# A change to a kernel

A Trainium2 kernel in raw Bass. Each change is traced through the code before it is run; then its result is given, and at the end why.

## The inputs

From the reference program:

~~~python
D_MODEL = 1024
BATCH = 1
SEQ = 1024
DEPTH = 2
N_A = DEPTH // 2
N_B = DEPTH - N_A
D_RNN = D_MODEL
LRU_BLOCK_W = 256
LRU_BLOCKS = D_RNN // LRU_BLOCK_W
CONV_W = 4
LRU_C = 8.0
N_HEADS = 16
HEAD_DIM = D_MODEL // N_HEADS
Q_BLOCK = 128
D_FF = ((8 * D_MODEL + 3 * 256 - 1) // (3 * 256)) * 256
EPS = 1e-6
kernel_name = "hawk_fox_yoco_hybrid"
_drawn_inputs = setup_inputs
def setup_inputs(seed: int = 0) -> dict:
    key = jax.random.key(seed)
    ks = jax.random.split(key, 20)
    f32 = jnp.float32
    nrm = lambda k, shape, fan_in: jax.random.normal(k, shape, f32) * (fan_in ** -0.5)
    gain = lambda k, shape: 1.0 + 0.01 * jax.random.normal(k, shape, f32)
    x = jax.random.normal(ks[0], (BATCH, SEQ, D_MODEL), f32)
    norm_mix = gain(ks[1], (DEPTH, D_MODEL))
    norm_ffn = gain(ks[2], (DEPTH, D_MODEL))
    w_ffn_in = nrm(ks[3], (DEPTH, D_MODEL, 2 * D_FF), D_MODEL)
    w_ffn_out = nrm(ks[4], (DEPTH, D_FF, D_MODEL), D_FF)
    w_rec_in = nrm(ks[5], (N_A, D_MODEL, 2 * D_RNN), D_MODEL)
    conv_w = nrm(ks[6], (N_A, CONV_W, D_RNN), CONV_W)
    conv_b = 0.01 * jax.random.normal(ks[7], (N_A, D_RNN), f32)
    w_lru_gates = nrm(ks[8], (N_A, LRU_BLOCKS, LRU_BLOCK_W, 2 * LRU_BLOCK_W), LRU_BLOCK_W)
    b_lru_gates = 0.01 * jax.random.normal(ks[9], (N_A, LRU_BLOCKS, 2 * LRU_BLOCK_W), f32)
    u = jax.random.uniform(ks[10], (N_A, D_RNN), f32, 0.9, 0.999)
    s = u ** (1.0 / LRU_C)
    lru_param = jnp.log(s) - jnp.log1p(-s)
    w_rec_out = nrm(ks[11], (N_A, D_RNN, D_MODEL), D_RNN)
    norm_kv = gain(ks[12], (D_MODEL,))
    w_kvf = nrm(ks[13], (D_MODEL, 2 * D_MODEL + N_HEADS), D_MODEL)
    b_forget = jnp.linspace(1.0, 5.0, N_HEADS, dtype=f32) + 0.1 * jax.random.normal(ks[14], (N_HEADS,), f32)
    w_q = nrm(ks[15], (N_B, D_MODEL, D_MODEL), D_MODEL)
    w_o = nrm(ks[16], (N_B, D_MODEL, D_MODEL), D_MODEL)
    norm_final = gain(ks[17], (D_MODEL,))
    return {"x": x, "norm_mix": norm_mix, "norm_ffn": norm_ffn, "w_ffn_in": w_ffn_in,
            "w_ffn_out": w_ffn_out, "w_rec_in": w_rec_in, "conv_w": conv_w, "conv_b": conv_b,
            "w_lru_gates": w_lru_gates, "b_lru_gates": b_lru_gates, "lru_param": lru_param,
            "w_rec_out": w_rec_out, "norm_kv": norm_kv, "w_kvf": w_kvf, "b_forget": b_forget,
            "w_q": w_q, "w_o": w_o, "norm_final": norm_final}
def setup_inputs(seed=0):
    import zlib
    import numpy as np
    out = dict(_drawn_inputs(seed))
    spreads = {}
    factors = {'norm_mix': 8.0,
     'norm_ffn': 17.058,
     'b_lru_gates': 8.0,
     'norm_kv': 101.22,
     'norm_final': 189.783,
     'conv_b': 3.266}
    for name, (base, spread) in spreads.items():
        noise = np.random.default_rng([zlib.crc32(name.encode()), seed]).standard_normal(out[name].shape)
        drawn = base * np.exp(spread * noise) if base else spread * noise
        out[name] = __import__('jax').numpy.asarray(drawn.astype(out[name].dtype))
    for name, factor in factors.items():
        out[name] = (out[name] * factor).astype(out[name].dtype)
    return out
~~~

## The kernel

This version passes the check below. Parts that the changes do not touch are left out, as marked.

~~~python
import concourse.bass as bass
from concourse import mybir
from contextlib import ExitStack
F32 = mybir.dt.float32
F32R = mybir.dt.float32r
BF16 = mybir.dt.bfloat16
ALU = mybir.AluOpType
ACT = mybir.ActivationFunctionType
AX = mybir.AxisListType
P = 128
BANK = 512
EPS = 1e-6
LRU_C = 8.0
NEG = -1e30
TINY = 1e-34
class Turns:
    def __init__(self, slots):
        self.total = [0] * slots
        self.segments = {}
    def plan(self, name, order, iters=1, first=0, stride=1):
        assert all(order.count(s) % stride == 0 for s in order)
        self.segments[name] = (list(self.total), order, first, stride)
        for s in order:
            self.total[s] += iters
        return self
    def use(self, name, j, i=0):
        base, order, first, stride = self.segments[name]
        s = order[j]
        per = order.count(s) // stride
# ... lines 30 to 39 stand in the diff
         (4, "T0"): ("Q", 0, 2), (4, "S0"): ("Q", 2, 4), (4, "T1"): ("Q", 4, 6), (4, "S1"): ("Q", 6, 8),
         (7, "T1"): ("nextV", 0, 8)}
LO_AT = {(0, "T2"): ("K", 0, 2), (0, "N0"): ("K", 2, 4), (0, "T3"): ("K", 4, 6), (0, "N1"): ("K", 6, 8),
         (4, "T2"): ("Q", 0, 2), (4, "N0"): ("Q", 2, 4), (4, "T3"): ("Q", 4, 6), (4, "N1"): ("Q", 6, 8),
         (7, "T1"): ("nextV", 0, 8)}
def pair_steps(with_w, with_p):
    steps = [(-1, s) for s in PAIR_START.split()]
    units = 2 * len(RANGE_ORDER)
    for u in range(units):
        for s in UNIT_STEPS[RANGE_ORDER[u % len(RANGE_ORDER)]].split():
            if u == 0 and s == "O" or u == units - 1 and s[0] in "SN":
                continue
            steps.append((u, s))
    steps.append((units, "O"))
    return [x for x in steps if (x[1] not in "aw" or with_w) and (x[1] != "p" or with_p)]
def hawk_fox_yoco(nc, x, norm_mix, norm_ffn, w_ffn_in, w_ffn_out, w_rec_in, conv_w, conv_b,
                  w_lru_gates, b_lru_gates, lru_param, w_rec_out, norm_kv, w_kvf, b_forget,
                  w_q, w_o, norm_final, out):
    S, D = x.shape[1], x.shape[2]
    KT = D // P
    FF = w_ffn_out.shape[1]
    GROUPS = FF // (2 * P)
    BLOCKS, LW = w_lru_gates.shape[1], w_lru_gates.shape[2]
    TAPS = conv_w.shape[1]
    HEADS = w_kvf.shape[1] - 2 * D
    HD = D // HEADS
    PAIRS = HEADS * HD // P
    QB = S // P
    RANGES = QB // 2
    UNITS = 2 * RANGES
    assert KT == 8 and S == 2 * BANK and LW == 2 * P and HD == 64 and FF % (2 * P) == 0
    V_MIX, V_FFN, V_KV, V_FINAL = 0, 2 * KT, 4 * KT, 5 * KT
    V_CONVB, V_LRU, V_CONVW, V_GATEB = 6 * KT, 7 * KT, 8 * KT, (8 + TAPS) * KT
    V_ALL = V_GATEB + BLOCKS * 2 * LW // P
    GATE_SLOT = 3
    pieces = Turns(4)
    pieces.plan("recA", [0, 1, 2, 0]).plan("recL", [1, 2, 0, 1, 2, 0], BLOCKS - 1, 1).plan("recE", [1, 2])
    pieces.plan("gates", [3], BLOCKS)
    for f in range(2):
        pieces.plan(f"ffn{f}A", [0, 1, 2, 0]).plan(f"ffn{f}L", [1, 2, 0, 1, 2, 0], GROUPS - 1, 1)
        pieces.plan(f"ffn{f}E", [1, 2])
        if f == 0:
            pieces.plan("forget", [3])
            pieces.plan("attA", [0, 1, 0, 0, 0]).plan("attL", [1, 0, 1, 1, 0, 1, 0, 0], (PAIRS - 2) // 2, 1, 2)
            pieces.plan("attZ", [1, 0]).plan("attE", [1])
    tiles = Turns(4)
    OUT_STAT = [0, 1, 2, 0, 1, 2, 0, 1, 3]
    tiles.plan("vec", [3]).plan("start", OUT_STAT)
    tiles.plan("recA", [0, 1, 2, 3] * 2).plan("recL", [0, 1, 2, 3] * 4, BLOCKS - 1, 1).plan("recE", OUT_STAT)
    for f in range(2):
        tiles.plan(f"ffn{f}A", [0, 1, 2, 3]).plan(f"ffn{f}L", [0, 1, 2, 3] * 3, GROUPS - 1, 1)
        tiles.plan(f"ffn{f}E", OUT_STAT)
        if f == 0:
            tiles.plan("forget", [3])
            tiles.plan("att", [1, 0] * QB + [2], PAIRS).plan("attE", OUT_STAT)
    tiles.plan("final", [0, 1, 2, 3] * 2)
    IN_FFN = [4 * BLOCKS, 4 * (BLOCKS + GROUPS)]
    OUT_FFN, OUT_ATT = [8 * BLOCKS, 8 * (BLOCKS + GROUPS + 1)], 8 * (BLOCKS + GROUPS)
    STAT = {"start": 0, "recE": 1, "ffn0E": 2, "attE": 3, "ffn1E": 4}
    LRU_STEPS, FORGET_STEPS = 16, 16
    T_PAIR = RANGES * (RANGES + 1)
    with ExitStack() as life:
        def sb(name, shape, dt, at=life):
            return at.enter_context(nc.sbuf_tensor(name, shape, dt))
        def sem(name):
            return life.enter_context(nc.semaphore(name))
        resid = sb("resid", [P, KT, S], F32)
        xh = sb("xh", [P, KT, S], F32R)
        xl = sb("xl", [P, KT, S], F32R)
        rstd = sb("rstd", [P, S], F32)
        raw = [sb(f"raw{s}", [P, 1024], F32) for s in range(2)]
# ... lines 111 to 120 left out
        with ExitStack() as att:
# ... lines 122 to 128 left out
            oh = sb("oh", [P, S], F32R, att)
# ... lines 130 to 132 left out
            o_tmp = sb("o_tmp", [P, S], F32, att)
# ... lines 134 to 175 left out
        v_filled = sem("v_filled")
# ... lines 177 to 223 left out
        o_added = sem("o_added")
        oh_ready = sem("oh_ready")
# ... lines 226 to 240 left out
        def ffn_piece(f, kind, g):
            what, j = kind[0], int(kind[1])
            if what == "O":
                return rows(w_ffn_out[f], g * (2 * P), j * BANK, BANK)
            return cols(w_ffn_in[f], g * (2 * P) + (j * P + (FF if what == "U" else 0)))
        def att_piece(kind, i):
            if kind == "O":
                return w_o[0][bass.ds(i * P, P), :]
            return cols(w_q[0] if kind == "Q" else w_kvf, i * P + (D if kind == "V" else 0))
# ... lines 250 to 253 left out
        GAIN = {"rec": V_MIX, "ffn0": V_FFN, "ffn1": V_FFN + KT, "K": V_KV, "V": V_KV, "Q": V_MIX + KT}
# ... lines 255 to 263 left out
        def att_free(kind, i):
            return {"V": (w_filled, i * 16 - 16), "O": (kq_filled, i * 4 + 4),
                    "K": (v_filled, i * 2 + 2), "Q": (kq_filled, i * 4 + 6)}[kind]
        FFN_START = [
            [(out_filled, 8 * (BLOCKS - 1)), (out_filled, 8 * BLOCKS - 4), (out_filled, 8 * BLOCKS),
             (in_filled, IN_FFN[0] + 1)],
            [(w_filled, 16 * (PAIRS - 1)), (out_filled, OUT_FFN[1]), (out_filled, OUT_FFN[1]),
# ... lines 271 to 274 left out
        def att_uses(i, loop=None, d=0):
            if loop is None and d == 0:
                return {"V": pieces.use("attA", 2), "K": pieces.use("attA", 3), "Q": pieces.use("attA", 4),
                        "nextV": pieces.use("attL", 0, 1), "nextO": pieces.use("attL", 1, 1)}
            if loop is None:
                return {"V": pieces.use("attZ", 0), "O": pieces.use("attZ", 1), "nextO": pieces.use("attE", 0)}
            at, nxt = 4 * d, (4, loop) if d == 0 else (0, loop + 2)
            return {"V": pieces.use("attL", at, loop), "O": pieces.use("attL", at + 1, loop),
                    "K": pieces.use("attL", at + 2, loop), "Q": pieces.use("attL", at + 3, loop),
                    "nextV": pieces.use("attL", *nxt), "nextO": pieces.use("attL", nxt[0] + 1, nxt[1])}
# ... lines 285 to 288 left out
        def s_tile(i, u, half):
            return tiles.use("att", 2 * u + half, i)
        def f_before(i):
            return i * 22 - 12 if not isinstance(i, int) or i > 0 else 4
        def kq_count(i, j, half):
            return i * 4 + (2 * j + half + 1)
        def tiles_before(u):
            return sum(range_of(v) + 1 for v in range(u))
        def pt_used_at(i, t):
            u = max(v for v in range(UNITS) if tiles_before(v) <= t)
            if t - tiles_before(u) == range_of(u):
                return o_filled, i * UNITS + (u + 1)
            return pt_used, i * (T_PAIR - UNITS) + (t + 1 - u)
# ... lines 302 to 305 left out
        def _(sp):
# ... lines 307 to 340 left out
            def load_ffn(f):
# ... lines 342 to 345 left out
                with sp.Fori(1, GROUPS) as g:
                    for j, kind in enumerate(("G0", "O0", "O1", "U0", "G1", "U1")):
                        is_out = kind[0] == "O"
# ... lines 349 to 357 left out
            for j, (kind, i) in enumerate((("K", 0), ("Q", 0), ("V", 0), ("K", 1), ("Q", 1))):
                load(pieces.use("attA", j), att_piece(kind, i))
            with sp.Fori(1, PAIRS - 2, 2) as i:
                for d in range(2):
                    for j, (kind, ahead) in enumerate((("V", 0), ("O", -1), ("K", 1), ("Q", 1))):
                        load(pieces.use("attL", 4 * d + j, i), att_piece(kind, i + (d + ahead)), 1 if kind == "O" else KT)
            load(pieces.use("attZ", 0), att_piece("V", PAIRS - 1))
            load(pieces.use("attZ", 1), att_piece("O", PAIRS - 2), 1)
            load(pieces.use("attE", 0), att_piece("O", PAIRS - 1), 1)
# ... lines 367 to 373 left out
        def _(pool):
# ... lines 375 to 390 left out
            with pool.Fori(0, PAIRS) as i:
                pool.wait_ge(oh_ready, i + 1)
                pool.tensor_tensor(ol[:, :], o_tmp[:, :], oh[:, :].bitcast(F32), ALU.subtract).then_inc(ol_ready, 1)
        @block.tensor
        def _(pe):
# ... lines 396 to 504 left out
            def projection_part(acc, piece, half, k, filled=kq_filled):
# ... lines 506 to 509 left out
                h = halves[half]
# ... lines 511 to 514 left out
            def output_part(acc, piece, m, half):
                slot, _ = piece
                w_hi, w_lo = stationary(slot, 0, m, BANK)
                h = halves[half]
                for p, (w, v) in enumerate(((w_hi, oh), (w_hi, ol), (w_lo, oh))):
                    last = pe.matmul(acc, w, v[:, h], start=(p == 0), stop=(p == 2))
                last.then_inc(w_filled, 1)
            def scores(i, u, half):
                j, n = u // RANGES, 2 * range_of(u) + half
                acc = claim(s_tile(i, u, half))
# ... lines 525 to 552 left out
            def values(i, u, m):
                j, r, t = u // RANGES, range_of(u), tiles_before(u) + m
                if m == 0:
                    pe.wait_ge(o_added, i * UNITS + u)
# ... lines 557 to 564 left out
            def pair(i, uses, with_w=True, with_p=True):
                w = p = f = 0
                read = {"a": f_before(i) - 1, "f": f_before(i)}
                for u, step in pair_steps(with_w, with_p):
                    m = int(step[1]) if len(step) > 1 else 0
                    if step in "AB":
                        half, bank = ("AB".index(step), "af"["AB".index(step)])
                        pe.wait_ge(f_drained, read[bank])
                        for k in range(KT):
                            projection_part(f_bank(step), uses["V"], half, k, v_filled)
                        f += 1
                        read[bank] = f_before(i) + f
                        if half == 0:
# ... lines 578 to 595 left out
                    elif step in "aw":
                        bank = "a" if step == "a" else "f"
                        if w == 0:
                            slot, n = uses["O"]
# ... lines 600 to 604 left out
                        output_part(f_bank(step), uses["O"], w // 2, w % 2)
                        w, f = w + 1, f + 1
                        read[bank] = f_before(i) + f
                    elif step == "p":
# ... lines 609 to 612 left out
                        projection_part(f_ps, uses["K" if p < 2 * KT else "Q"], p // KT % 2, p % KT)
                        p += 1
            def wo_tile(piece, tile, m):
# ... lines 616 to 618 left out
                split_product(acc, [(wh[slot][:, m * P:(m + 1) * P], wl[slot][:, m * P:(m + 1) * P],
                                     oh[:, :], ol[:, :])]).then_inc(out_filled, 1)
            pe.wait_ge(drained[3], tiles.use("forget", 0)[1])
            for j in range(2):
                for half in range(2):
                    pe.wait_ge(f_drained, 2 * j + half)
                    for k in range(KT):
                        projection_part(f_ps, pieces.use("attA", j), half, k)
            pe.wait_ge(c_ready, 2)
            pair(0, att_uses(0), with_w=False)
            with pe.Fori(1, PAIRS - 2, 2) as i:
                for d in range(2):
                    pair(i + d, att_uses(i + d, i, d))
            pair(PAIRS - 1, att_uses(PAIRS - 1, None, 1), with_p=False)
            pe.wait_ge(ol_ready, PAIRS)
            pe.wait_ge(ptl_ready, PAIRS * T_PAIR)
            pe.wait_ge(o_added, PAIRS * UNITS)
            pe.wait_ge(f_drained, f_before(PAIRS - 1) + 16)
# ... lines 637 to 649 left out
        def _(act):
            def split_hi(use, free, gain=None, k0=0, k1=KT):
                slot, n = use
                if k0 == 0:
                    act.wait_ge(loaded[slot], n * 16)
                    if free is not None:
                        act.wait_ge(*free)
                if gain is None:
                    act.activation(wh[slot][:, :], raw[slot][:, :], ACT.Copy).then_inc(hi_ready[slot], 1)
                    return
                for k in range(k0, k1):
                    last = act.activation(wh[slot][:, k * P:(k + 1) * P], raw[slot][:, k * P:(k + 1) * P],
                                          ACT.Copy, scale=vec[:, gain + k:gain + k + 1])
                if k1 == KT:
                    last.then_inc(hi_ready[slot], 1)
            def halves_of_resid(seg, k):
                slot, t = tiles.use(seg, k)
                act.wait_ge(drained[slot], t)
                if seg != "ffn1E":
                    act.activation(xh[:, k, :], resid[:, k, :], ACT.Copy).then_inc(xh_ready, 1)
# ... lines 670 to 682 left out
            for j in range(2):
                split_hi(pieces.use("recA", j), None, GAIN["rec"])
            root("start")
            def conv_high(b, t):
                act.wait_ge(conv_ready, b * 2 + (t + 1))
                act.activation(ch[:, t, :], tmp[1 + 2 * t][:, :], ACT.Copy).then_inc(ch_ready, 1)
# ... lines 689 to 714 left out
            def y_high(b, t):
                act.wait_ge(y_ready, b * 2 + (t + 1))
                act.activation(yh[:, t, :], tmp[2][:, :], ACT.Copy).then_inc(yh_ready, 1)
            g = GAIN["rec"]
            act.wait_ge(lru_step, LRU_STEPS)
            split_hi(pieces.use("recA", 2), None, g)
            conv_high(0, 0)
            split_hi(pieces.use("recA", 3), (in_filled, 1), g)
            conv_high(0, 1)
            def rec_gates(seg, first, b, last):
                for j in range(2 if last else 3):
                    if last:
                        split_hi(pieces.use("recE", j), REC_END[j])
                    else:
                        split_hi(pieces.use("recL", j, b + 1), rec_free(j, b + 1), g)
                lru_gates(seg, first, b, 0)
                y_high(b, 0)
                if not last:
                    split_hi(pieces.use("recL", 3, b + 1), rec_free(3, b + 1))
                lru_gates(seg, first, b, 1)
                if not last:
                    split_hi(pieces.use("recL", 4, b + 1), rec_free(4, b + 1))
                y_high(b, 1)
            def rec_body(b, last):
# ... lines 739 to 741 left out
                split_hi(pieces.use("recL", 5, b), rec_free(5, b), g)
                split_hi(pieces.use("gates", 0, b), (gates_filled, b * 4))
# ... lines 744 to 747 left out
            split_hi(pieces.use("gates", 0, 0), None)
# ... lines 749 to 759 left out
            def ffn(f):
# ... lines 761 to 764 left out
                    act.wait_ge(drained[slot], n)
                    act.activation(tmp[t][:, :], tmp[t][:, :], ACT.Silu).then_inc(silu_ready, 1)
                def h_high(grp, t):
                    act.wait_ge(h_ready, grp * 2 + (2 * f * GROUPS + t + 1))
                    act.activation(hh[:, t, :], tmp[2 + t][:, :], ACT.Copy).then_inc(hh_ready, 1)
                split_hi(pieces.use(seg0, 2), FFN_START[f][2], g)
                silu(seg0, 0, 0, 0)
                split_hi(pieces.use(seg0, 3), FFN_START[f][3], g)
                h_high(0, 0)
                split_hi(pieces.use(seg, 0, 1), ffn_free(f, 0, 1), g)
                silu(seg0, 2, 0, 1)
                split_hi(pieces.use(seg, 1, 1), ffn_free(f, 1, 1))
                h_high(0, 1)
                def body(grp, last):
                    split_hi(pieces.use(seg, 2, grp), ffn_free(f, 2, grp))
                    silu(seg, 0, grp, 0)
                    split_hi(pieces.use(seg, 3, grp), ffn_free(f, 3, grp), g)
                    split_hi(pieces.use(seg, 4, grp), ffn_free(f, 4, grp), g)
                    split_hi(pieces.use(seg, 5, grp), ffn_free(f, 5, grp), g)
                    h_high(grp, 0)
                    if last:
                        split_hi(pieces.use(f"ffn{f}E", 0), FFN_END[f][0])
                    else:
                        split_hi(pieces.use(seg, 0, grp + 1), ffn_free(f, 0, grp + 1), g)
                    silu(seg, 10, grp, 1)
                    if last:
                        split_hi(pieces.use(f"ffn{f}E", 1), FFN_END[f][1])
                    else:
                        split_hi(pieces.use(seg, 1, grp + 1), ffn_free(f, 1, grp + 1))
                    h_high(grp, 1)
                with act.Fori(1, GROUPS - 1) as grp:
                    body(grp, False)
                body(GROUPS - 1, True)
            epilogue("recE", [lambda: split_hi(pieces.use("ffn0A", 0), FFN_START[0][0], GAIN["ffn0"]),
                              lambda: split_hi(pieces.use("ffn0A", 1), FFN_START[0][1], GAIN["ffn0"])])
            ffn(0)
            epilogue("ffn0E", [lambda: split_hi(pieces.use("forget", 0), (gates_filled, 4 * BLOCKS), V_KV),
                               lambda: split_hi(pieces.use("attA", 0), ATT_START[0], V_KV)])
            split_hi(pieces.use("attA", 1), ATT_START[1], GAIN["Q"])
            act.wait_ge(forget_dve, 3)
            act.activation(o_tmp[0:HEADS, :], o_tmp[0:HEADS, :], ACT.Exp).then_inc(forget_act, 1)
            act.wait_ge(forget_dve, 4)
            act.activation(ps[1][0:HEADS, :], probs[0][0:HEADS, 0, :], ACT.Ln).then_inc(forget_act, 1)
            split_hi(pieces.use("attA", 2), (kq_filled, 2), V_KV)
            def high_k(i, drains):
                act.wait_ge(s_filled, i * 2 * QB)
                act.wait_ge(f_drained, drains)
                for j in range(2):
                    mine = slice(j * HD, (j + 1) * HD)
                    last = act.activation(kh[mine, j, :], kv_tmp[mine, :], ACT.Copy)
                last.then_inc(kh_ready, 1)
                act.wait_ge(kh_ready, i + 1)
                for j in range(2):
                    mine, other = slice(j * HD, (j + 1) * HD), slice((1 - j) * HD, (2 - j) * HD)
                    act.activation(kh[other, j, :], kh[mine, j, :].bitcast(F32), ACT.Copy).then_inc(kdup_ready, 1)
            high_k(0, 2)
            act.wait_ge(forget_dve, FORGET_STEPS)
            act.activation(c2[0:HEADS, :], o_tmp[0:HEADS, :], ACT.Copy).then_inc(c_ready, 1)
            def high_q(i, drains):
                act.wait_ge(f_drained, drains)
                for j in range(2):
                    mine = slice(j * HD, (j + 1) * HD)
                    act.activation(qs[mine, j, :], q_tmp[mine, :], ACT.Copy).then_inc(qh_ready, 1)
                for j in range(2):
# ... lines 829 to 834 stand in the diff
                act.wait_ge(nmax_ready, i * 2 * QB + (n + 1))
                if u >= 2:
                    act.wait_ge(t_filled, i * T_PAIR + tiles_before(u - 1))
                act.activation(probs[u % 2][:, half, 0:w], ps[slot][:, 0:w], ACT.Exp,
# ... lines 839 to 844 stand in the diff
                        act.wait_ge(vt_filled, i + 1)
                        slot, _ = tiles.use("att", 2 * QB, i)
                        src = ps[slot][:, :].rearrange("p (b j d) -> p j b d", b=QB, j=2)
                        act.activation(vs[:, 0, :, 0, :], src[:, 0], ACT.Copy)
                        act.activation(vs[:, 1, :, 0, :], src[:, 1], ACT.Copy).then_inc(vh_ready, 1)
                    elif step[0] == "S":
                        exponentials(i, u + 1, m)
                    elif step[0] == "T":
                        t = tiles_before(u) + m
                        width = 4 * P if m < range_of(u) else 3 * P
                        act.wait_ge(t_filled, i * T_PAIR + (t + 1))
                        if t >= 2:
                            act.wait_ge(*pt_used_at(i, t - 2))
                        act.activation(pth[t % 2][:, 0:width], t_ps[t % 2][:, 0:width], ACT.Copy).then_inc(pth_ready, 1)
                    elif step == "O":
                        act.wait_ge(o_filled, i * UNITS + u)
                        if u >= 3:
                            act.wait_ge(o_added, i * UNITS + (u - 2))
                        act.activation(o_low[(u - 1) % 2][:, :], o_ps[HD:P, :], ACT.Copy).then_inc(o_low_ready, 1)
                    if with_p and (u, step) in HI_AT:
                        kind, k0, k1 = HI_AT[u, step]
                        free = {"K": att_free("K", i), "Q": att_free("Q", i),
                                "nextV": (kq_filled, 4) if static else att_free("V", i + 1)}[kind]
# ... lines 868 to 881 stand in the diff
            ffn(1)
            for k in range(KT):
                halves_of_resid("ffn1E", k)
            root("ffn1E")
            for b in range(1, QB, 2):
                slot, n = tiles.use("final", b)
                act.wait_ge(rows_filled, b + 1)
                if b >= 4:
                    act.wait_ge(rows_stored[b % 4], 16)
                act.wait_ge(rows_ready, b)
                act.activation(tmp[b % 4][:, :], ps[slot][:, :], ACT.Copy).then_inc(rows_ready, 1)
        @block.vector
        def _(dve):
            def split_lo(use, gain=None, k0=0, k1=KT):
                slot, n = use
                if k0 == 0:
                    dve.wait_ge(hi_ready[slot], n)
                if gain is None:
                    dve.tensor_tensor(wl[slot][:, :], raw[slot][:, :], wh[slot][:, :].bitcast(F32),
                                      ALU.subtract).then_inc(lo_ready[slot], 1)
                    return
                for k in range(k0, k1):
                    c = slice(k * P, (k + 1) * P)
                    last = dve.scalar_tensor_tensor(out=wl[slot][:, c], in0=raw[slot][:, c],
                                                    scalar=vec[:, gain + k:gain + k + 1],
                                                    in1=wh[slot][:, c].bitcast(F32), op0=ALU.mult, op1=ALU.subtract)
                if k1 == KT:
                    last.then_inc(lo_ready[slot], 1)
            def low_half(seg, k):
                dve.wait_ge(xh_ready, STAT[seg] * KT + k + 1)
                dve.tensor_tensor(xl[:, k, :], resid[:, k, :], xh[:, k, :].bitcast(F32),
                                  ALU.subtract).then_inc(xl_ready, 1)
            def mean_square(seg):
                slot, _ = tiles.use(seg, 8)
                dve.wait_ge(stat_filled, STAT[seg] + 1)
                dve.tensor_scalar(rstd[:, :], ps[slot][:, :], 1.0 / D, EPS, ALU.mult, ALU.add).then_inc(drained[slot], 1)
            def inverse_root(seg):
                dve.wait_ge(root_ready, STAT[seg] + 1)
                dve.reciprocal(rstd[:, :], rstd[:, :]).then_inc(rstd_ready, 1)
                dve.wait_ge(rstd_ready, STAT[seg] + 1)
            def scaled(dst, tile, filled, count):
                slot, n = tile
                dve.wait_ge(filled, count)
                dve.tensor_tensor(dst, ps[slot][:, :], rstd[:, :], ALU.mult).then_inc(drained[slot], 1)
            def add_tile(tile, m, count):
                slot, _ = tile
                dve.wait_ge(out_filled, count)
                dve.tensor_tensor(resid[:, m, :], ps[slot][:, :], resid[:, m, :], ALU.add).then_inc(drained[slot], 1)
            dve.wait_ge(vec_filled, 1)
            dve.tensor_copy(vec[:, :], ps[3][:, 0:V_ALL]).then_inc(drained[3], 1)
            dve.wait_ge(drained[3], 1)
            lp = vec[:, V_LRU:V_LRU + KT]
            dve.scalar_tensor_tensor(out=lru[:, 0, :], in0=lp, scalar=-1.0, in1=lp, op0=ALU.mult,
                                     op1=ALU.min).then_inc(lru_step, 1)
            dve.wait_ge(lru_step, 2)
            steps = [2]
            def lru_next(ins, more=1):
                ins.then_inc(lru_step, 1)
                steps[0] += more
                dve.wait_ge(lru_step, steps[0])
            lru_next(dve.tensor_scalar(lru[:, 2, :], lru[:, 1, :], 1.0, None, ALU.add), 2)
            lru_next(dve.tensor_scalar(lru[:, 4, :], lru[:, 2, :], -1.0, None, ALU.add))
            lru_next(dve.tensor_scalar(lru[:, 5, :], lru[:, 4, :], 0.0, None, ALU.is_equal))
            lru_next(dve.tensor_tensor(lru[:, 4, :], lru[:, 4, :], lru[:, 5, :], ALU.add))
# ... lines 946 to 964 left out
            for j in range(2):
                split_lo(pieces.use("recA", j), g)
# ... lines 967 to 1012 left out
            def rec_lru(seg, first, b, last):
                for j in range(2 if last else 3):
                    if last:
                        split_lo(pieces.use("recE", j))
                    else:
                        split_lo(pieces.use("recL", j, b + 1), g)
                lru_scan(seg, first, b, 0)
                y_low(b, 0)
                if not last:
                    split_lo(pieces.use("recL", 3, b + 1))
                lru_scan(seg, first, b, 1)
                if not last:
                    split_lo(pieces.use("recL", 4, b + 1))
                y_low(b, 1)
            def rec_body(b, last):
# ... lines 1028 to 1042 left out
                split_lo(pieces.use("recL", 5, b), g)
                add(6)
                split_lo(pieces.use("gates", 0, b))
# ... lines 1046 to 1048 left out
            split_lo(pieces.use("recA", 2), g)
            conv_in("recA", 0, 0)
            conv("recA", 0, 0)
            split_lo(pieces.use("recA", 3), g)
# ... lines 1053 to 1058 left out
            split_lo(pieces.use("gates", 0, 0))
# ... lines 1060 to 1077 left out
            def ffn(f):
# ... lines 1079 to 1092 left out
                split_lo(pieces.use(seg0, 2), gain)
                gate(seg0, 0, 0, 0)
                split_lo(pieces.use(seg0, 3), gain)
                hidden(seg0, 1, 0, 0)
                h_low(0, 0)
                split_lo(pieces.use(seg, 0, 1), gain)
                gate(seg0, 2, 0, 1)
                split_lo(pieces.use(seg, 1, 1))
                hidden(seg0, 3, 0, 1)
                h_low(0, 1)
                def body(grp, last):
                    split_lo(pieces.use(seg, 2, grp))
                    gate(seg, 0, grp, 0)
                    for j in range(2):
                        split_lo(pieces.use(seg, 3 + j, grp), gain)
                        for m in range(4 * j, 4 * j + 4):
                            add_tile(tiles.use(seg, 1 + m, grp), m, grp * KT + (OUT_FFN[f] + m + 1 - KT))
                    split_lo(pieces.use(seg, 5, grp), gain)
                    hidden(seg, 9, grp, 0)
                    h_low(grp, 0)
                    if last:
                        split_lo(pieces.use(f"ffn{f}E", 0))
                    else:
                        split_lo(pieces.use(seg, 0, grp + 1), gain)
                    gate(seg, 10, grp, 1)
                    if last:
                        split_lo(pieces.use(f"ffn{f}E", 1))
                    else:
                        split_lo(pieces.use(seg, 1, grp + 1))
# ... lines 1122 to 1126 left out
            epilogue("recE", 8 * (BLOCKS - 1), [lambda: split_lo(pieces.use("ffn0A", 0), GAIN["ffn0"]),
                                                lambda: split_lo(pieces.use("ffn0A", 1), GAIN["ffn0"])])
            ffn(0)
            epilogue("ffn0E", OUT_FFN[0] + 8 * (GROUPS - 1), [lambda: split_lo(pieces.use("forget", 0), V_KV),
                                                              lambda: split_lo(pieces.use("attA", 0), V_KV)])
            z, e = probs[1][0:HEADS].rearrange("p a n -> p (a n)"), o_tmp[0:HEADS, :]
            one_e, d = probs[0][0:HEADS, 0, :], probs[0][0:HEADS, 1, :]
            log1p, lost = ps[1][0:HEADS, :], ps[2][0:HEADS, :]
            done = [1]
            def chain(ins):
                ins.then_inc(forget_dve, 1)
                done[0] += 1
                dve.wait_ge(forget_dve, done[0])
            def project_half(i, j, half, count):
                h = slice(half * BANK, (half + 1) * BANK)
                dve.wait_ge(kq_filled, count)
                if j == 0:
                    dve.tensor_tensor(kv_tmp[:, h], f_ps, rstd[:, h], ALU.mult).then_inc(f_drained, 1)
                else:
                    dve.scalar_tensor_tensor(out=q_tmp[:, h], in0=f_ps, scalar=float(HD) ** -0.5, in1=rstd[:, h],
                                             op0=ALU.mult, op1=ALU.mult).then_inc(f_drained, 1)
            def low_k(i):
                dve.wait_ge(kh_ready, i + 1)
                for j in range(2):
                    mine = slice(j * HD, (j + 1) * HD)
                    dve.tensor_tensor(kl[mine, j, :], kv_tmp[mine, :], kh[mine, j, :].bitcast(F32),
                                      ALU.subtract).then_inc(kl_ready, 1)
            split_lo(pieces.use("attA", 1), GAIN["Q"])
            f_slot, f_n = tiles.use("forget", 0)
            dve.memset(c2[:, :].bitcast(F32), 0.0)
            dve.wait_ge(forget_filled, 1)
            dve.tensor_tensor(z, ps[f_slot][0:HEADS, :], rstd[0:HEADS, :], ALU.mult).then_inc(drained[f_slot], 1)
            dve.wait_ge(drained[f_slot], f_n)
            dve.wait_ge(bforget_loaded, 16)
            chain(dve.tensor_scalar(z, z, bforget[:, 0:1], None, ALU.add))
            evac_kq = lambda j, half: project_half(0, j, half, kq_count(0, j, half))
            chain(dve.scalar_tensor_tensor(out=e, in0=z, scalar=-1.0, in1=z, op0=ALU.mult, op1=ALU.min))
            dve.wait_ge(forget_act, 1)
            chain(dve.tensor_scalar(one_e, e, 1.0, None, ALU.add))
            chain(dve.tensor_scalar(d, one_e, -1.0, None, ALU.add))
            chain(dve.tensor_scalar(lost, d, 0.0, None, ALU.is_equal))
            evac_kq(0, 0)
            chain(dve.tensor_tensor(d, d, lost, ALU.add))
            chain(dve.reciprocal(d, d))
            dve.wait_ge(forget_act, 2)
            chain(dve.tensor_tensor(log1p, log1p, e, ALU.mult))
            chain(dve.tensor_tensor(log1p, log1p, d, ALU.mult))
            evac_kq(0, 1)
            chain(dve.tensor_tensor(d, lost, e, ALU.mult))
            chain(dve.tensor_tensor(log1p, log1p, d, ALU.add))
            chain(dve.tensor_scalar(z, z, 0.0, None, ALU.min))
            chain(dve.tensor_tensor(z, z, log1p, ALU.subtract))
            evac_kq(1, 0)
            chain(dve.memset(one_e, 1.0))
            chain(dve.tensor_tensor_scan(e, one_e, z, 0.0, ALU.mult, ALU.add))
            assert done[0] == FORGET_STEPS, done
            evac_kq(1, 1)
            split_lo(pieces.use("attA", 2), V_KV)
            low_k(0)
            dve.wait_ge(c_ready, 1)
            dve.tensor_tensor(c2[32:32 + HEADS, :], e, c2[0:HEADS, :].bitcast(F32), ALU.subtract).then_inc(c_ready, 1)
            def pair(i, uses, with_w=True, with_p=True):
                for j in range(2):
                    mine, other = slice(j * HD, (j + 1) * HD), slice((1 - j) * HD, (2 - j) * HD)
                    dve.wait_ge(qh_ready, i * 2 + (j + 1))
                    dve.tensor_tensor(qs[other, j, :], q_tmp[mine, :], qs[mine, j, :].bitcast(F32),
                                      ALU.subtract).then_inc(ql_ready, 1)
                    dve.tensor_scalar(sel[:, j, :], ones[:, :], negsel[:, bass.ds(i * 2 + j, 1)], None,
                                      ALU.mult).then_inc(sel_ready, 1)
                w = p = 0
                for u, step in pair_steps(with_w, with_p):
# ... lines 1198 to 1203 stand in the diff
                        dve.tensor_tensor(kv_tmp[:, h], f_bank(step), rstd[:, h], ALU.mult).then_inc(f_drained, 1)
                    elif step == "Y":
                        slot, _ = tiles.use("att", 2 * QB, i)
                        dve.wait_ge(vh_ready, i + 1)
                        src = ps[slot][:, :].rearrange("p (b j d) -> p j b d", b=QB, j=2)
                        dve.tensor_tensor(vs[:, 0, :, 1, :], src[:, 0], vs[:, 0, :, 0, :].bitcast(F32), ALU.subtract)
                        dve.tensor_tensor(vs[:, 1, :, 1, :], src[:, 1], vs[:, 1, :, 0, :].bitcast(F32),
                                          ALU.subtract).then_inc(drained[slot], 1)
                    elif step[0] == "S":
                        n, wide = 2 * (u + 1) + m, (2 * range_of(u + 1) + m + 1) * P
                        slot, _ = s_tile(i, u + 1, m)
                        dve.wait_ge(s_filled, i * 2 * QB + (n + 1))
                        dve.tensor_reduce(nmax[:, n:n + 1], ps[slot][:, 0:wide], AX.X, ALU.max,
                                          negate=True).then_inc(nmax_ready, 1)
                    elif step[0] == "N":
                        n, wide = 2 * (u + 1) + m, (2 * range_of(u + 1) + m + 1) * P
                        slot, s_n = s_tile(i, u + 1, m)
                        dve.wait_ge(drained[slot], s_n)
                        dve.reciprocal(rinv[:, n:n + 1], rsum[:, n:n + 1]).then_inc(rinv_ready, 1)
                        dve.wait_ge(rinv_ready, i * 2 * QB + (n + 1))
                        pr = probs[(u + 1) % 2][:, m, 0:wide]
                        dve.tensor_scalar(pr, pr, rinv[:, n:n + 1], None, ALU.mult).then_inc(p_ready, 1)
                    elif step[0] == "T":
                        t = tiles_before(u) + m
                        width = 4 * P if m < range_of(u) else 3 * P
                        dve.wait_ge(pth_ready, i * T_PAIR + (t + 1))
                        dve.tensor_tensor(ptl[t % 2][:, 0:width], t_ps[t % 2][:, 0:width],
                                          pth[t % 2][:, 0:width].bitcast(F32), ALU.subtract).then_inc(ptl_ready, 1)
                    elif step == "O":
                        v = u - 1
                        j, r = v // RANGES, range_of(v)
                        dve.wait_ge(o_low_ready, i * UNITS + u)
                        dve.tensor_tensor(o_tmp[j * HD:(j + 1) * HD, r * 2 * P:(r + 1) * 2 * P], o_ps[0:HD, :],
                                          o_low[v % 2][:, :], ALU.add).then_inc(o_added, 1)
                    elif step in "aw":
                        h = slice(w % 2 * BANK, (w % 2 + 1) * BANK)
                        dve.wait_ge(w_filled, i * 16 + (w + 1 - 16))
                        dve.tensor_tensor(resid[:, w // 2, h], f_bank(step), resid[:, w // 2, h], ALU.add).then_inc(f_drained, 1)
                        w += 1
                    elif step == "p":
                        p += 1
                        if p % KT == 0:
                            q = p // KT - 1
                            project_half(i + 1, q // 2, q % 2, kq_count(i + 1, q // 2, q % 2))
                    if with_p and (u, step) in LO_AT:
                        kind, k0, k1 = LO_AT[u, step]
# ... lines 1250 to 1256 stand in the diff
                    pair(i + d, att_uses(i + d, i, d))
            pair(PAIRS - 1, att_uses(PAIRS - 1, None, 1), with_p=False)
            epilogue("attE", OUT_ATT,
                     [lambda: split_lo(pieces.use("ffn1A", 0), GAIN["ffn1"]), lambda: None])
            split_lo(pieces.use("ffn1A", 1), GAIN["ffn1"])
            ffn(1)
            epilogue("ffn1E", OUT_FFN[1] + 8 * (GROUPS - 1), [lambda: None, lambda: None])
            for k in range(KT):
                dve.scalar_tensor_tensor(out=resid[:, k, :], in0=resid[:, k, :],
                                         scalar=vec[:, V_FINAL + k:V_FINAL + k + 1], in1=rstd[:, :],
                                         op0=ALU.mult, op1=ALU.mult).then_inc(y_final, 1)
            for b in range(0, QB, 2):
                dve.wait_ge(rows_filled, b + 1)
                if b >= 4:
                    dve.wait_ge(rows_stored[b % 4], 16)
                if b >= 1:
                    dve.wait_ge(rows_ready, b)
                dve.tensor_copy(tmp[b % 4][:, :], ps[tiles.use("final", b)[0]][:, :]).then_inc(rows_ready, 1)
_INS = ["x", "norm_mix", "norm_ffn", "w_ffn_in", "w_ffn_out", "w_rec_in", "conv_w", "conv_b", "w_lru_gates",
        "b_lru_gates", "lru_param", "w_rec_out", "norm_kv", "w_kvf", "b_forget", "w_q", "w_o", "norm_final"]
def kernel(**inputs):
    import numpy as np
    import concourse.bacc as bacc
    from concourse.bass_utils import run_bass_kernel_spmd
    nc = bacc.Bacc("TRN2", target_bir_lowering=False, num_devices=1)
    arrays, args = {}, []
    for name in _INS:
        a = np.ascontiguousarray(inputs[name])
        arrays[f"in_{name}"] = a
        args.append(nc.dram_tensor(f"in_{name}", a.shape, mybir.dt.from_np(a.dtype), kind="ExternalInput").ap())
    out = nc.dram_tensor("out", inputs["x"].shape, F32, kind="ExternalOutput").ap()
    hawk_fox_yoco(nc, *args, out)
    r = run_bass_kernel_spmd(nc, [arrays], core_ids=[0])
    return r.results[0]["out"]
~~~

## The check

Each version is built for the chip and then run in the instruction-level simulator with its race detector on. The run must end, and the outputs must be finite and agree with the reference within bounds. A version can fail by a data race, a semaphore race, a deadlock, NaN or inf, wrong values, a read of memory that it has not written, or a refusal by the build. The simulator fills memory that was never written with NaN and refuses most reads of bytes that still belong to an earlier tile.

## Change 1, to the kernel above

~~~diff
--- before.py
+++ after.py
@@ -30,10 +30,10 @@
         return s, i * per + (base[s] - first * per + order[:j].count(s) + 1)
 RANGE_ORDER = [3, 0, 2, 1]
 UNIT_STEPS = {
-    3: "O T0 S0 T1 V0 S1 a T2 V1 N0 w T3 V2 N1 a V3",
+    3: "O T0 T1 S0 a V0 T2 S1 V1 T3 w N0 V2 N1 a V3",
     0: "O T0 S0 p p p V0 S1 N0 N1 p p p p p",
-    2: "O T0 S0 T1 V0 S1 a T2 V1 N0 w V2 N1 a",
-    1: "O T0 S0 T1 p V0 S1 p p V1 N0 N1 p p p p p",
+    2: "O T0 T1 S0 a V0 T2 S1 V1 N0 w V2 N1 a",
+    1: "O T0 T1 S0 p V0 S1 p V1 p N0 N1 p p p p p",
 }
 PAIR_START = "A S0 S1 N0 N1 B a X w Y a w"
 HI_AT = {(0, "T0"): ("K", 0, 2), (0, "S0"): ("K", 2, 4), (0, "T1"): ("K", 4, 6), (0, "S1"): ("K", 6, 8),
@@ -829,6 +829,9 @@
                     mine, other = slice(j * HD, (j + 1) * HD), slice((1 - j) * HD, (2 - j) * HD)
                     act.wait_ge(kl_ready, i * 2 + (j + 1))
                     act.activation(kl[other, j, :], kl[mine, j, :].bitcast(F32), ACT.Copy).then_inc(kdup_ready, 1)
+            def high_o(i):
+                act.wait_ge(o_added, i * UNITS + UNITS)
+                act.activation(oh[:, :], o_tmp[:, :], ACT.Copy).then_inc(oh_ready, 1)
             def exponentials(i, u, half):
                 n, w = 2 * u + half, (2 * range_of(u) + half + 1) * P
                 slot, _ = s_tile(i, u, half)
@@ -839,6 +842,9 @@
                                bias=nmax[:, n:n + 1], accum_out=rsum[:, n:n + 1]).then_inc(drained[slot], 1)
             def pair(i, uses, with_w=True, with_p=True, static=False):
                 high_q(i, 4 if static else f_before(i))
+                if with_w:
+                    high_o(i - 1)
+                    split_hi(uses["O"], att_free("O", i))
                 for u, step in pair_steps(False, False):
                     m = int(step[1]) if len(step) > 1 else 0
                     if step == "X":
@@ -868,14 +874,14 @@
                         split_hi(uses[kind], free, GAIN[kind[-1]], k0, k1)
                         if kind == "nextV":
                             high_k(i + 1, f_before(i + 1) - 1)
-                split_hi(uses["nextO"], att_free("O", i + 1) if with_p else (v_filled, 2 * PAIRS))
-                act.wait_ge(o_added, i * UNITS + UNITS)
-                act.activation(oh[:, :], o_tmp[:, :], ACT.Copy).then_inc(oh_ready, 1)
+                    if not with_p and (u, step) == (UNITS - 1, "T1"):
+                        split_hi(uses["nextO"], (v_filled, 2 * PAIRS))
             pair(0, att_uses(0), with_w=False, static=True)
             with act.Fori(1, PAIRS - 2, 2) as i:
                 for d in range(2):
                     pair(i + d, att_uses(i + d, i, d))
             pair(PAIRS - 1, att_uses(PAIRS - 1, None, 1), with_p=False)
+            high_o(PAIRS - 1)
             epilogue("attE", [lambda: split_hi(pieces.use("ffn1A", 0), FFN_START[1][0], GAIN["ffn1"]),
                               lambda: None])
             split_hi(pieces.use("ffn1A", 1), FFN_START[1][1], GAIN["ffn1"])
@@ -1198,6 +1204,8 @@
                     m = int(step[1]) if len(step) > 1 else 0
                     if step in "AB":
                         half = "AB".index(step)
+                        if half == 1 and with_w:
+                            split_lo(uses["O"])
                         h = slice(half * BANK, (half + 1) * BANK)
                         dve.wait_ge(kl_ready, i * 2 + 2)
                         dve.wait_ge(v_filled, i * 2 + (half + 1))
@@ -1250,7 +1258,8 @@
                         split_lo(uses[kind], GAIN[kind[-1]], k0, k1)
                         if kind == "nextV":
                             low_k(i + 1)
-                split_lo(uses["nextO"])
+                    if not with_p and (u, step) == (UNITS - 1, "T1"):
+                        split_lo(uses["nextO"])
             pair(0, att_uses(0), with_w=False)
             with dve.Fori(1, PAIRS - 2, 2) as i:
                 for d in range(2):
~~~

### Trace

1. The diff, hunk by hunk.
 - `UNIT_STEPS`: the strings for ranges 3, 2 and 1 are reordered; range 0 is unchanged. PE, ACT and DVE all walk these strings. They touch `t_ps`, `pth`, `ptl`, `probs`, `ps`, the f banks, `nmax_ready`, and, through the `HI_AT` and `LO_AT` keys, `wh`/`wl` and `hi_ready`/`lo_ready`. `HI_AT` and `LO_AT` are not edited.
 - ACT `high_o(i)`: new helper. It waits on `o_added`, writes `oh` from `o_tmp`, and increments `oh_ready`.
 - ACT `pair`: after `high_q`, when `with_w`, it calls `high_o(i - 1)` and `split_hi(uses["O"], att_free("O", i))`.
 - ACT tail of `pair`: the `nextO` split and the `oh` copy are removed. The last pair splits `nextO` at (7, "T1").
 - ACT after the pairs: `high_o(PAIRS - 1)`.
 - DVE at "B": `split_lo(uses["O"])` when `with_w`.
 - DVE tail of `pair`: `nextO` is removed, and for the last pair it moves to (7, "T1").

2. Step counts in the new strings. Range 3 has T0 to T3, V0 to V3, S0, S1, N0, N1 and "a w a". Range 2 has three T, three V and "a w a". Range 1 has two T, two V and 1+1+1+5 = 8 p. Over eight units, a/w give 2·(3+3) = 12, plus 4 in `PAIR_START`, which is 16. The p total is 4·8 = 32. These match `f_before` (2 + 16 + 4 = 22 drains per pair) and `w_filled` (16 per pair). The counts close.

3. Does the piece order per slot survive moving O? `attA` is [0,1,0,0,0], so K1 and Q1 of pair 0 use slot 0, nextV is `attL` 0 (slot 1) and nextO is `attL` 1 (slot 0). Pair 1 (loop 1, d=0) has "O" at index `at + 1` = 1, the same use. For d=1, O is index 5, equal to the previous pair's `nxt[0] + 1`. For pair 7, `attZ` 1 is slot 0, which follows loop 5's last Q. The order on slot 0 stays K, Q, O, so the numbers n still run up by one.

4. Is `oh` ready for its readers and free of earlier ones? `high_o(i - 1)` waits `(i - 1) * UNITS + UNITS` = 8i, the same value as the removed wait. For pair 1 that is 8, reached by DVE's last "O" of pair 0 (`o_added` +1 per unit). That O depends on `o_filled` from PE, issued after all pair-0 products. `att_free("O", i)` gives `(kq_filled, i*4+4)`; for i = 1 that is 8. Pair 0 projects K and Q for pair 1, so `kq_filled` goes from 4 to 8 before the pair ends. ACT gets past both waits without needing PE's new "a". The consumer wait inside PE's "a" is in lines left out.

5. Does DVE's `split_lo(uses["O"])` at "B" wait on something later? DVE reaches B after S0, S1, N0, N1. ACT does `split_hi` O before its own S0, so `hi_ready` of O comes earlier. PE's "a" follows B. No cycle is seen here.

6. Do the reordered T steps keep buffers apart? For range 3, PE runs T0, T1, S0, a, V0, T2. ACT's T2 waits `pt_used_at(i, t - 2)`; in unit 0 with t = 2 this is t−2 = 0, so `pt_used` must reach 1, supplied by V0, which precedes T2 on PE. T3 waits for V1, which also precedes it. Those waits point backwards in the PE order.

7. Now the keys whose position matters. `HI_AT` for K in unit 0: T0 (0,2), S0 (2,4), T1 (4,6), S1 (6,8). Unit 0 has range 3, so the new ACT order is T0, T1, S0, T2, S1, T3 (N steps aside). The chunks run 0-2, 4-6, 2-4, 6-8. The first still holds `k0 == 0` with the waits, and the last, at S1, holds `k1 == KT` and increments `hi_ready[slot]`. So all eight chunks are written, and the increment comes after S1's `exponentials`.

8. `LO_AT` for K in unit 0: T2 (0,2), N0 (2,4), T3 (4,6), N1 (6,8). The new DVE order is T0, T1, S0, T2, S1, T3, N0, N1. T2 comes first with `k0 == 0`, where `split_lo` runs `dve.wait_ge(hi_ready[slot], n)`. Is that increment available when DVE stands at T2? In the old string, "O T0 S0 T1 V0 S1 a T2", S1 came before T2. In the new string T2 comes before S1.

9. Run pair 0, unit 0. DVE at T2 does its `ptl` subtract, then `(0, "T2") in LO_AT` and `with_p` is true, so it waits on `hi_ready[0]`. K is `attA` 3: with base b on slot 0, uses 0 and 2 come earlier, so n = b + 3. ACT has raised the count to b + 2 with K0 and V0. The third increment sits in `split_hi` at (0, "S1"), after `exponentials(i, u + 1, m)`.

10. What does that ACT step wait for? With u = 0 and m = 1, `exponentials(0, 1, 1)` has n = 2·1 + 1 = 3 and runs `act.wait_ge(nmax_ready, i * 2 * QB + (n + 1))`, that is 4. `nmax_ready` is raised by DVE's "S" steps: S0 and S1 of `PAIR_START` give 2, S0 of unit 0 gives 3, and S1 of unit 0 gives 4. That S1 stands after T2 on DVE. Each engine runs its own instruction stream, and the Trainium skill's architecture page says engines synchronise only through semaphores; its TensorE page makes ACT and DVE strict FIFO. DVE's wait at T2 therefore holds back its S1 reduction.

11. Could anything else supply either value? `hi_ready[0]` rises only once per piece in `split_hi`, and the next piece on slot 0 (Q, at u = 4) is later on ACT. The only printed increment of `nmax_ready` is the `tensor_reduce` in the S branch. So DVE waits at T2 for ACT's S1, and ACT waits at S1 for DVE's S1. The cycle does not depend on timing. ACT reaches S1 without other trouble: its T2 only needs PE's transpose.

12. The remaining places: unit 4 has the same shape for Q, with `hi_ready` again raised at (4, "S1") and awaited at (4, "T2"), so it would close the same loop. At (7, "T1"), nextV's `HI_AT` and `LO_AT` sit on the same step, and the last pair's `nextO` does likewise, with `(v_filled, 16)` already reached by pair 7's A and B. Neither adds a cycle.

13. Weighing: the slot order, the `oh` waits and the step counts hold on the printed lines. The cycle in steps 8 to 11 occurs in the first pair on every schedule, before any of the moved O work runs, since pair 0 has `with_w=False`. The forecast is that the run stops with DVE and ACT waiting on each other in pair 0, unit 0.

Verdict before the run: it deadlocks (chance of passing: 3 in 100).

### Result

The version deadlocked.

~~~text
DeadlockException: Deadlock detected!
simulate(): machine quiescent with 30 timeline(s) still parked — deadlock:
  core 0 I-218: parked on SemWait { wait: SyncWait { sync_type: semaphore, id: 111, ant_name: Some("lo_ready0"), wait_mode: sem_ge_imm, wait_value: Some(33), wait_reg: None }, receive_overhead_ns: 0 }
  core 0 I-2275: parked on SemWait { wait: SyncWait { sync_type: semaphore, id: 173, ant_name: Some("ptl_ready"), wait_mode: sem_ge_imm, wait_value: Some(4), wait_reg: None }, receive_overhead_ns: 29 }
  core 0 I-428: parked on SemWait { wait: SyncWait { sync_type: semaphore, id: 177, ant_name: Some("oh_ready"), wait_mode: sem_ge_reg, wait_value: None, wait_reg: Some("Pool_tmp_425") }, receive_overhead_ns: 35 }
  core 0 I-6099: parked on SemWait { wait: SyncWait { sync_type: semaphore, id: 169, ant_name: Some("nmax_ready"), wait_mode: sem_ge_imm, wait_value: Some(4), wait_reg: None }, receive_overhead_ns: 8 }
[cut]
~~~

## Trying a fix

Steps 8 to 11 found it: `nmax_ready` at 4 is ACT's wait in `exponentials(0, 1, 1)`; DVE's `hi_ready[0]` wait at T2 lies in the cut part. Low splits must begin after DVE's S1 reduction, in unit 0 and, by the same slip, unit 4.

~~~diff
--- before.py
+++ after.py
@@ -40,6 +40,6 @@
          (4, "T0"): ("Q", 0, 2), (4, "S0"): ("Q", 2, 4), (4, "T1"): ("Q", 4, 6), (4, "S1"): ("Q", 6, 8),
          (7, "T1"): ("nextV", 0, 8)}
-LO_AT = {(0, "T2"): ("K", 0, 2), (0, "N0"): ("K", 2, 4), (0, "T3"): ("K", 4, 6), (0, "N1"): ("K", 6, 8),
-         (4, "T2"): ("Q", 0, 2), (4, "N0"): ("Q", 2, 4), (4, "T3"): ("Q", 4, 6), (4, "N1"): ("Q", 6, 8),
+LO_AT = {(0, "S1"): ("K", 0, 2), (0, "T3"): ("K", 2, 4), (0, "N0"): ("K", 4, 6), (0, "N1"): ("K", 6, 8),
+         (4, "S1"): ("Q", 0, 2), (4, "T3"): ("Q", 2, 4), (4, "N0"): ("Q", 4, 6), (4, "N1"): ("Q", 6, 8),
          (7, "T1"): ("nextV", 0, 8)}
 def pair_steps(with_w, with_p):
~~~

DVE now raises `nmax_ready` before it waits for the high half, so ACT can finish S1 and raise `hi_ready`. All eight chunks are still written, and `lo_ready` still rises at N1, before the p steps that read the piece. The remaining risk is a second fault in the moved O split, the `oh` copy or the T order, which no run has reached yet. The printed waits there look backward-pointing, so passing is likely. Chance of passing: 83 in 100.

The patched version passed the check.

The pass confirms the new `LO_AT` places in units 0 and 4 together, and the moved O work with them; neither unit was tested alone, and nothing ran on a chip. The patch cures the fault. DVE gives up low splitting at T2, and at `S1` it now waits for ACT's `S1`. Two wordings need correction. "Low splits must begin after DVE's S1 reduction" is one way: ending the high chunks before ACT's `exponentials(0, 1, 1)` would also do. "The T order, which no run has reached yet" is false: the failing run had passed T0 and T1 in the new order.

## Why change 1 failed

The rule that decides the case is in the code: on an engine that takes its steps in order, a wait may not stand before the step that lets the other engine raise the awaited count. The Trainium skill's strict FIFO for ACT and DVE supports it.

Before the change, `S1` stood before `T2` in the range-3 string, so the DVE reduction came ahead of the first low chunk. A chip would hang too with the failing order (not run).

The trace in hindsight. Steps 8 to 10 decided it.

Step 11 is false where it says ACT's "T2 only needs PE's transpose": in unit 0, t = 2, so ACT also runs `act.wait_ge(*pt_used_at(i, t - 2))`, with `pt_used` reaching 1, as step 6 itself says. The outcome stands: the message shows ACT parked on `nmax_ready` at 4, its wait in `S1`, which comes after its T2.

Step 6 rested on left-out PE lines for what raises `pt_used`; step 4 left the consumer wait on `oh` open for the same reason.

The failing run stopped before pair 1, so it tested none of the moved O work. The patched version keeps that work and passed in the simulator. The second cycle named in step 12, unit 4, is absent there, because the same patch moves its keys.

To carry over. When steps in a shared order string are moved, replay every table keyed by step name on each engine: the step that raises a semaphore must not itself wait for something the waiting engine issues after its wait.
